# A change to a kernel

A Trainium2 kernel in Tile. Each change is traced through the code before it is run; then its result is given, and at the end why.

## The inputs

From the reference program:

~~~python
D_MODEL = 1024
BATCH = 1
SEQ = 1024
DEPTH = 1
D_MIX = D_MODEL
ATT_WIDTH = D_MIX // 2
SSD_WIDTH = D_MIX - ATT_WIDTH
HEAD_DIM = 64
N_Q_HEADS = ATT_WIDTH // HEAD_DIM
N_KV_HEADS = 2
Q_PER_KV = N_Q_HEADS // N_KV_HEADS
ROPE_AXIS_DIM = HEAD_DIM // 2
ROPE_THETA = 10000.0
Q_BLOCK = 128
GRID_W = 64
SSD_HEAD_DIM = 64
SSD_HEADS = SSD_WIDTH // SSD_HEAD_DIM
SSD_GROUPS = 2
HEADS_PER_GROUP = SSD_HEADS // SSD_GROUPS
D_STATE = 128
CONV_WIDTH = 5
CONV_CH = SSD_WIDTH + 2 * SSD_GROUPS * D_STATE
CHUNK = 128
N_DIRS = 2
D_FF = 2816
PLE_DIM = 256
N_NORMS = 4
ALPHA = (2.0 * DEPTH) ** 0.25
BETA = (8.0 * DEPTH) ** -0.25
SPLIT_SIZES = [N_Q_HEADS * HEAD_DIM, N_KV_HEADS * HEAD_DIM, N_KV_HEADS * HEAD_DIM,
               SSD_WIDTH, SSD_WIDTH, SSD_GROUPS * D_STATE, SSD_GROUPS * D_STATE,
               N_DIRS * SSD_HEADS]
IN_PROJ_WIDTH = sum(SPLIT_SIZES)
SPLIT_POINTS = [int(v) for v in np.cumsum(SPLIT_SIZES)[:-1]]
LN_EPS = 1e-5
RMS_EPS = 1e-6
~~~

The reference program's inputs, by name, type and shape:

~~~text
x: float32 [1, 1024, 1024]
p: float32 [1, 1, 1024, 256]
ln_g: float32 [1, 4, 1024]
ln_b: float32 [1, 4, 1024]
ffn1_w_in: float32 [1, 1024, 5632]
ffn1_w_out: float32 [1, 2816, 1024]
w_in: float32 [1, 1024, 2320]
q_norm: float32 [1, 64]
k_norm: float32 [1, 64]
conv_w: float32 [1, 5, 1024]
conv_b: float32 [1, 1024]
dt_bias: float32 [1, 2, 8]
a_log: float32 [1, 2, 8]
d_skip: float32 [1, 8]
ssd_norm: float32 [1, 512]
w_out: float32 [1, 1024, 1024]
ffn2_w_in: float32 [1, 1024, 5632]
ffn2_w_out: float32 [1, 2816, 1024]
ple_w: float32 [1, 256, 1024]
ple_gate_w: float32 [1, 1024, 1024]
ple_gate_b: float32 [1, 1024]
~~~

## The kernel

This version passes the check below. Parts that the changes do not touch are left out, as marked.

~~~python
import math
from contextlib import ExitStack, contextmanager
import numpy as np
import concourse.bass as bass
import concourse.tile as tile
from concourse import mybir
F32 = mybir.dt.float32
F32R = mybir.dt.float32r
BF16 = mybir.dt.bfloat16
AF = mybir.ActivationFunctionType
ALU = mybir.AluOpType
AX = mybir.AxisListType
PSUM = bass.MemoryType.PSUM
DRAM = bass.MemoryType.DRAM
P = 128
S = 1024
D = 1024
NT = S // P
KD = D // P
DFF = 2816
NF = DFF // P
NP = NF // 2
# ... lines 23 to 30 left out
class Layer:
    def __init__(self, ctx, tc, I, out):
        self.ctx, self.tc, self.nc, self.I, self.out = ctx, tc, tc.nc, I, out
# ... lines 34 to 38 left out
        self.ring = ctx.enter_context(tc.tile_pool(name="ring", bufs=10))
        self.xp = ctx.enter_context(tc.tile_pool(name="xp", bufs=1))
# ... lines 41 to 50 left out
    def in_order(self, *engines):
        cur = self.nc.cur_bb
        traced = cur.bb.instructions
        last = traced[-1]
        yield
        assert self.nc.cur_bb is cur
        start = next(k for k in reversed(range(len(traced))) if traced[k] is last) + 1
        dep = mybir.DependencyInfo(mybir.DependencyClass.NoSync, mybir.DependencyReason.DATA)
        before = {}
# ... lines 60 to 64 left out
    def last(self, engine):
        traced = self.nc.cur_bb.bb.instructions
        return next(i for i in reversed(traced) if i.engine == engine)
    def behind(self, engine):
        return self.tc.issue_after(self.last(engine))
# ... lines 70 to 72 left out
        self.rp = ctx.enter_context(self.tc.tile_pool(name="rawp", bufs=n, side="right"))
    def raw(self, src, n=1024):
        r = self.rp.tile([P, 1024], F32, name="raw")
        self.nc.sync.dma_start(out=r[:, :n], in_=src)
        return r
    def split(self, src, n=512, pool=None, eng=None):
        return self.split_into((pool or self.ring).tile([P, 2, 512], F32R, name="blk"), src, n, eng)
# ... lines 80 to 87 left out
    def wload(self, src, pool=None):
        r = self.raw(src)
        return [self.split(r[:, i * 512:(i + 1) * 512], pool=pool) for i in range(2)]
# ... lines 91 to 98 left out
        V = self.nc.vector
        t = self.small.tile([P, 16], F32, name="rs_t")[:, :n]
        V.tensor_tensor(out=t, in0=r, in1=r, op=ALU.mult)
        V.tensor_tensor(out=t, in0=t, in1=v, op=ALU.mult)
        V.tensor_scalar(out=t, in0=t, scalar1=-0.5, scalar2=1.5, op0=ALU.mult, op1=ALU.add)
        V.tensor_tensor(out=r, in0=r, in1=t, op=ALU.mult)
# ... lines 105 to 146 left out
        V = self.nc.vector
        mv, r, h, t, s, m = k[:, 0:2], *(k[:, i:i + 1] for i in range(3, 8))
        V.scalar_tensor_tensor(out=t, in0=r, scalar=h, in1=r, op0=ALU.mult, op1=ALU.mult)
        V.scalar_tensor_tensor(out=s, in0=t, scalar=1.5, in1=r, op0=ALU.add, op1=ALU.mult)
        V.scalar_tensor_tensor(out=m, in0=mv[:, 0:1], scalar=-1.0, in1=s, op0=ALU.mult, op1=ALU.mult)
    def ln_apply(self, a, k, gb, n=1):
        V = self.nc.vector
# ... lines 154 to 158 left out
        V.scalar_tensor_tensor(out=t, in0=r, scalar=h, in1=r, op0=ALU.mult, op1=ALU.mult)
        V.scalar_tensor_tensor(out=s, in0=t, scalar=1.5, in1=r, op0=ALU.add, op1=ALU.mult)
# ... lines 161 to 183 left out
    def put(self, X, name, k, c, src):
        self.put_later(X, name, k, c, src)()
    def put_later(self, X, name, k, c, src):
        hi, lo = X[name]
# ... lines 188 to 194 left out
    def mixed_sums(self, g, u, tmp, G):
        left, steps = self.mixed_steps(g, u, tmp, G)
        for do in steps:
            do()
        return left
    def mixed_steps(self, g, u, tmp, G):
        a11, a12, a21, a22 = g[:, :512], g[:, 512:], u[:, :512], u[:, 512:]
        s1, s2, s3, s4 = (tmp.tile([P, 512], F32, name=f"s{i + 1}") for i in range(4))
        return (s2, s1, s3, a22, s4), [
            lambda: G.tensor_tensor(out=s1, in0=a21, in1=a22, op=ALU.add),
            lambda: G.tensor_tensor(out=s2, in0=s1, in1=a11, op=ALU.subtract),
            lambda: G.tensor_tensor(out=s3, in0=a11, in1=a21, op=ALU.subtract),
            lambda: G.tensor_tensor(out=s4, in0=a12, in1=s2, op=ALU.subtract)]
    def gate_blocks(self, g):
        return [self.split(g[:, i * 512:(i + 1) * 512]) for i in range(2)]
    def ffn_first(self, X, tmp, sg, g):
        w = self.gate_blocks(g)
        p = [self.product(w[i], X[b]) for i, b in enumerate(("B11", "B21"))]
        return self.first_kept(sg, p)
    def first_kept(self, sg, p):
        self.nc.scalar.copy(out=sg[:, 512:], in_=p[0])
        return self.first_sum(sg, p)
    def first_sum(self, sg, p):
        self.nc.vector.tensor_tensor(out=sg[:, :512], in0=sg[:, 512:], in1=p[1], op=ALU.add)
        return sg[:, 512:], sg
    def right_sums(self, c, i, wo):
        nc, V = self.nc, self.nc.vector
        pool = c.enter_context(self.tc.tile_pool(name=f"wsum{i}", bufs=1))
        to = [self.dram.tile([4, P, 512], F32, name=f"wT{i}_{q}") for q in range(NP)]
        lo, hi = slice(0, 512), slice(512, 1024)
        made = []
        def store():
            for dst, src in made:
                nc.sync.dma_start(out=dst, in_=src)
            made.clear()
        def load(q):
            w1, w2 = (pool.tile([P, D], F32, name=n) for n in ("wr1", "wr2"))
            nc.sync.dma_start(out=w1, in_=wo[2 * q])
            nc.sync.dma_start(out=w2, in_=wo[2 * q + 1])
            return w1, w2, pool.tile([P, 512], F32, name="wt2")
        def sums(q, w1, w2, t):
            V.tensor_tensor(out=w1[:, lo], in0=w1[:, hi], in1=w1[:, lo], op=ALU.subtract)
            V.tensor_tensor(out=t, in0=w2[:, hi], in1=w1[:, lo], op=ALU.subtract)
            V.tensor_tensor(out=w1[:, hi], in0=w2[:, hi], in1=w1[:, hi], op=ALU.subtract)
            V.tensor_tensor(out=w2[:, lo], in0=w2[:, lo], in1=t, op=ALU.subtract)
            for k, src in enumerate((w1[:, lo], t, w1[:, hi], w2[:, lo])):
                made.append((to[q][k], src))
        tiles = {}
        def step(n):
            q = n // 2
            if n % 2:
                return sums(q, *tiles[q])
            with self.behind(mybir.EngineType.SP):
                store()
                if q < NP:
                    tiles[q] = load(q)
        return pool, to, [lambda n=n: step(n) for n in range(2 * NP + 1)]
    def left_factors(self, i, tmp):
        nc, V = self.nc, self.nc.vector
        hS = [self.dram.tile([7, P, 512], F32, name=f"hS{i}_{j}") for j in range(NP)]
        lo, hi = slice(0, 512), slice(512, 1024)
        even = []
        def store(f, h):
            def put(k, src):
                nc.sync.dma_start(out=hS[f // 2][k], in_=src)
            def combine(name, a, b, op=ALU.subtract):
                t = tmp.tile([P, 512], F32, name=name)
                V.tensor_tensor(out=t, in0=a, in1=b, op=op)
                return t
            if f % 2 == 0:
                put(0, h[:, lo])
                put(6, combine("h3", h[:, lo], h[:, hi]))
                even.append(h)
            else:
                e = even.pop()
                put(1, h[:, lo])
                put(3, h[:, hi])
                s1 = combine("h1", e[:, hi], h[:, hi], ALU.add)
                s2 = combine("h2", s1, e[:, lo])
                put(4, s1)
                put(2, s2)
                put(5, combine("h3", h[:, lo], s2))
        return hS, store
    def ffn_rest(self, X, tmp, to, blocks, p1, sg, between=(), G=None):
        between = list(between)
        nc = self.nc
        V, G, A = nc.vector, G or nc.gpsimd, nc.scalar
        b2, b1, b3, b22, b4 = blocks
        u2, u3, p5 = (tmp.tile([P, 512], F32, name=name) for name in ("u2", "u3", "p5"))
        V.tensor_tensor(out=u2, in0=p1, in1=self.product(b2, X["T2"]), op=ALU.add)
        if between:
            between.pop(0)()
        A.copy(out=p5, in_=self.product(b1, X["T1"]))
        if between:
            between.pop(0)()
        V.tensor_tensor(out=u3, in0=u2, in1=self.product(b3, X["T3"]), op=ALU.add)
        G.tensor_tensor(out=u2, in0=u2, in1=p5, op=ALU.add)
        G.tensor_tensor(out=p5, in0=u3, in1=p5, op=ALU.add)
        V.tensor_tensor(out=u3, in0=u3, in1=self.product(b22, X["T4"]), op=ALU.add)
        V.tensor_tensor(out=sg[:, 512:], in0=u2, in1=self.product(b4, X["B22"]), op=ALU.add)
        A.activation(out=sg, in_=sg, func=AF.Silu)
# ... lines 296 to 302 stand in the diff
            p1, sg = pre[f] if f < len(pre) else self.ffn_first(X, tmp, tmp.tile([P, S], F32, name="sg"), g)
            return (g, u, tmp), p1, sg
# ... lines 305 to 317 stand in the diff
    def slot(self):
        names = [f"x{j}{h}{u}" for h in range(2) for u in range(2) for j in "hl"]
        self.slots = (self.slots + 1) % 8
        return self.xp.tile([P, 4, 512], F32R, name=names[self.slots])
    def ring_raw(self, src):
        r = self.ring.tile([P, 1024], F32, name="blk")
        self.nc.sync.dma_start(out=r, in_=src)
        return r
    def ffn_strassen(self, c, hS, wo, wT, acc, load, affine, hooks, last):
        nc = self.nc
        V, A = nc.vector, nc.scalar
        mp = c.enter_context(self.tc.tile_pool(name="macc", bufs=1))
        scale = 0.5 / ALPHA
        lo, hi = slice(0, 512), slice(512, 1024)
        C = {"11": (0, lo), "12": (0, hi), "21": (4, lo), "22": (4, hi)}
        M = {}
        products = ((0, lambda j: wo[2 * j][:, lo], 1), (1, lambda j: wo[2 * j + 1][:, lo], "11"), (2, lambda j: wT[j][1], 6),
                    (4, lambda j: wT[j][0], 5), (5, lambda j: wo[2 * j + 1][:, hi], "12"), (3, lambda j: wT[j][3], "21"), (6, lambda j: wT[j][2], 7))
        raws, parts = {}, {}
        def fetch(n):
            (k, right, _), j = products[n // NP], n % NP
            raws[n] = self.ring.tile([P, 2, 512], F32, name="blk")
            nc.sync.dma_start(out=raws[n][:, 0], in_=hS[j][k])
            nc.sync.dma_start(out=raws[n][:, 1], in_=right(j))
        def split(n):
            r = raws.pop(n)
            b = parts[n] = self.slot().rearrange("p (b l) c -> p b l c", l=2)
            A.copy(out=b[:, :, 0], in_=r)
            self.lo(b[:, :, 1], r, b[:, :, 0])
        def quarter(to, q):
            t, m = C[to]
            return acc[t + q][:, m]
        def onto(out, ps, a):
            V.scalar_tensor_tensor(out=out, in0=ps, scalar=scale, in1=a, op0=ALU.mult, op1=ALU.add)
        def add(to, i, q):
            a = quarter(to, q)
            V.tensor_tensor(out=a, in0=a, in1=M[i][q], op=ALU.add)
        def evict(to, q, ps):
            if to == 1:
                A.activation(out=M[1][q], in_=ps, func=AF.Identity, scale=scale)
            elif to == 6:
                onto(M[1][q], ps, M[1][q])
            elif to == 5:
                onto(M[5][q], ps, M[1][q])
            else:
                for to in (to,) if to in C else ("21", "22"):
                    onto(quarter(to, q), ps, quarter(to, q))
        def behind(to):
            with self.behind(mybir.EngineType.SP):
                load(*C[to])
        adds = [[], [("11", 1)], [], [], [("12", 5), ("22", 5), ("21", 1)], [], []]
        loads = {(0, 5): "11", (1, 5): "12", (2, 5): "21", (3, 1): "22"}
        made_of = {1: ("11",), 2: ("12",), 3: ("21", "22")}
        n, fetched, made = 0, 0, 0
        for p, (_, _, to) in enumerate(products):
            if p == 0 or p == 3:
                i = 1 if p == 0 else 5
                M[i] = [mp.tile([P, 512], F32, name=f"M{i}{q}") for q in range(4)]
            ps = [self.pss() for _ in range(4)] if p % 2 else [b[:, q * 512:(q + 1) * 512] for b in (self.psb(), self.psb()) for q in range(2)]
            todo = [do for to in made_of.get(p, ()) for do in affine(*C[to])]
            todo += [lambda a=(t, i, q): add(*a) for t, i in adds[p] for q in range(4)]
            for j in range(NP):
                while fetched < min(n + 9, NP * len(products)):
                    fetch(fetched)
                    fetched += 1
                while made < min(n + 6, NP * len(products)):
                    split(made)
                    made += 1
                if (p, j) in loads:
                    behind(loads[p, j])
                for work in hooks.get((p, j), ()):
                    work()
                b = parts.pop(n)
# ... lines 391 to 400 left out
            with self.in_order(mybir.EngineType.DVE):
                for q in range(4):
                    evict(to, q, ps[q])
                    if p == len(products) - 1:
                        last(q)
    def ffn_y(self, c, i, x, hS, wo, wT, weights, after=None, xln=None):
# ... lines 407 to 409 left out
        pools = [c.enter_context(tc.tile_pool(name=f"acc{i}{side}", bufs=1, side=side)) for side in ("right", "left")]
# ... lines 411 to 422 left out
        self.slots = -1
        def in_other(src):
            r = self.ring_raw(src)
            blocks.extend(self.split(r[:, k * 512:(k + 1) * 512], pool=other) for k in range(2))
# ... lines 427 to 439 left out
                t = count["turn"]
                norm(t + 1)
                if t % 4 == 0:
                    new.append([[self.slot() for _ in "hl"] for u in range(2)])
                self.to_xT(acc[t], new, t, t < 4)
                count["turn"] += 1
        hooks = {(2 + k // 2, 2 + 5 * (k % 2)): [lambda w=w: in_other(w)] for k, w in enumerate(weights)}
        def tables():
            with self.behind(mybir.EngineType.SP):
                lnp.extend(self.load_ln(i, tp, ("s1", "s2")))
        hooks[1, 7] = [tables]
        for t in range(4):
            hooks[5, 2 + 2 * t] = [lambda t=t: stats.append(self.ln_stats(acc[t]))]
            hooks[5, 3 + 2 * t] = [lambda t=t: norm(t + 1)]
            hooks[6, NP - 4 + t] = [lambda t=t: turn(t + 1)]
        def last(q):
            stats.append(self.ln_stats(acc[4 + q]))
            if q:
                norm(4 + q + q // 3)
        with ExitStack() as c2:
            if xln is not None:
                xgb = self.load_ln(xln, c2.enter_context(tc.tile_pool(name="xgb", bufs=1, side="right")))
            self.ffn_strassen(c2, hS, wo, wT, acc, load, affine, hooks, last)
        self.rp = c.enter_context(tc.tile_pool(name=f"rawy{i}", bufs=2))
        return acc, new, blocks, tp, turn
    def begin(self, pool, tmp, spare):
        nc, I = self.nc, self.I
        V, A = nc.vector, nc.scalar
        self.eD = self.dram.tile([NT, P, D], F32, name="eD")
        a = slice(0, 512)
        first = [pool.tile([P, 4, 512], F32, name=f"xET4{j}") for j in "hl"]
        first = [t[:, k] for t in first for k in range(4)]
        todo = []
        kept = [where.tile([P, 4, 512], F32, name=name) for where, name in ((self.xp, "xh10"), (self.xp, "xl10"), (pool, "xET3h"), (self.xp, "xl11"))]
        def loaded(src):
            r, b = first.pop(0), self.ring.tile([P, 2, 512], F32R, name="blk")
            nc.sync.dma_start(out=r, in_=src)
            todo.append((b, r))
            return b
        def ple_unit(i, t, n):
            c = slice((t % 4) * P, (t % 4 + 1) * P)
            o = self.pss()
            self.mm3(o, [((pT[t // 4][k][:, 0, c], pT[t // 4][k][:, 1, c]), (we[n][k][:, 0], we[n][k][:, 1])) for k in range(2)])
            e = kept[i // 4][:, i % 4]
            A.copy(out=e, in_=o)
            with self.behind(mybir.EngineType.SP):
                nc.sync.dma_start(out=self.eD[t][:, n * 512:(n + 1) * 512], in_=e)
        pT, we = [[], []], [[], []]
        def load_p(h, k):
            pT[h].append(loaded(I["pT"][:, k, h * 512:(h + 1) * 512]))
        def load_e(n, k):
            we[n].append(loaded(I["we"][n][:, k * 512:(k + 1) * 512]))
        for k in range(2):
            load_p(0, k)
            load_e(0, k)
        for load in (load_e, load_p):
            for k in range(2):
                load(1, k)
        nc.sync.dma_start(out=self.ident, in_=I["ident"])
        raws = []
        for k in range(4):
            for src in (I["xT"][:, k], I["xT"][:, k + 4]):
                i = len(raws)
                if i < 7:
                    r = self.rp.tile([P, D], F32, name="raw") if i < 5 else spare.tile([P, D], F32, name=f"wr{i - 4}")
                    nc.sync.dma_start(out=r, in_=src)
                    raws.append((r[:, :512], r[:, 512:]))
                else:
                    raws.append([tmp.tile([P, 512], F32, name=n) for n in ("h1", "h2")])
                    for j, r in enumerate(raws[-1]):
                        nc.sync.dma_start(out=r, in_=src[:, j * 512:(j + 1) * 512])
        sg = [tmp.tile([P, S], F32, name="sg") for f in range(3)]
# ... lines 512 to 517 stand in the diff
            self.split_into(b, r)
        X = dict(B11=self.unit(0, 0), B21=self.unit(0, 1))
        def rest(n):
            return [pool.tile([P, 4, 512], F32R, name=f"xE{n}{j}") for j in "hl"]
        X["T2"] = rest("T2")
        def put(name, k, src):
            return lambda: self.put(X, name, k, a, src)
        def less(out, x, y):
            return lambda: V.tensor_tensor(out=out, in0=x, in1=y, op=ALU.subtract)
        w = {}
        def left(f, i):
            def do():
                w[f, i] = self.split(sg[f][:, i * 512:(i + 1) * 512])
            return do
        def sum1(k):
            return [less(r11[k], r12[k], r11[k]), less(s[k], r22[k], r11[k])]
        def staggered(first, then):
            return first(0) + sum((first(k + 1) + then(k) for k in range(3)), []) + then(3)
        def b11(k):
            return [put("B11", k, r11[k])]
        def b21(k):
            return [put("B21", k, r21[k])]
        def t2(k):
            return [put("T2", k, s[k])]
        def sum4(k):
            return [less(r21[k], r21[k], s[k])]
        beside = [[], b11(0) + b21(0), [], b11(1) + b21(1) + sum1(0), [], b11(2) + b21(2) + sum1(1), b11(3) + b21(3) + sum1(2), sum1(3),
                  t2(0) + sum4(0), t2(1) + sum4(1), t2(2) + sum4(2), t2(3) + sum4(3), [left(0, 0), left(0, 1)], [left(1, 0), left(1, 1)], [], []]
        units = [(t, n) for u in range(2) for n in range(2) for t in range(u * 4, u * 4 + 4)]
        for i, ((t, n), work) in enumerate(zip(units, beside)):
            ple_unit(i, t, n)
            for do in work:
                do()
        work = []
        X["T1"], X["T3"], X["T4"] = self.unit(1, 0), rest("T3"), rest("T4")
        a11, a12, a21, a22 = (gu[:, i, j * 512:(j + 1) * 512] for i in range(2) for j in range(2))
        m = [tmp.tile([P, 512], F32, name=f"s{k + 1}") for k in range(4)]
        blocks0 = []
        def block(src):
            return lambda: blocks0.append(self.split(src))
        work += [lambda: V.tensor_tensor(out=m[0], in0=a21, in1=a22, op=ALU.add), less(m[1], m[0], a11), block(m[1]), block(m[0])]
        work += [put("T1", k, r11[k]) for k in range(4)] + [left(2, 0), left(2, 1), less(m[2], a11, a21)]
        work += staggered(lambda k: [less(r12[k], r22[k], r12[k])], lambda k: [put("T3", k, r12[k])])
        work += [block(m[2]), less(m[3], a12, m[1])]
        work += [put("T4", k, r21[k]) for k in range(4)]
        work += [block(a22), block(m[3])]
        X["B22"] = None
        def b22(k):
            def do():
# ... lines 567 to 573 stand in the diff
            p = [self.product(w[f, i], X[b]) for i, b in enumerate(("B11", "B21"))]
            for _ in range(n):
                work.pop(0)()
            A.copy(out=p1, in_=p[0])
            V.tensor_tensor(out=sg[f][:, :512], in0=p1, in1=p[1], op=ALU.add)
# ... lines 579 to 585 stand in the diff
        V = vpool.tile([P, NT, NKV, 2, HD], F32R, name="V")
        pool = c.enter_context(tc.tile_pool(name="qk", bufs=1))
        K = pool.tile([P, NKV, 2, S], F32R, name="K")
        Q = pool.tile([P, NQ, S], F32R, name="Q")
        self.qkv = (Q, K, V)
        self.dt = self.decays.tile([P, NT, 16], F32, name="dt")
        with ExitStack() as c2:
            self.qkv_part(c2, xT)
        with ExitStack() as c2:
            self.xn_pool, wk = (c2.enter_context(tc.tile_pool(name=n, bufs=2)) for n in ("xturn", "xwork"))
            prep = self.ssd_prep(c2.enter_context(tc.tile_pool(name="prep", bufs=1)))
            self.xbc_part(c2, wk, xT, prep)
    def bcast(self, pool, name, key, n):
        t = pool.tile([P, n], F32, name=name)
        self.nc.sync.dma_start(out=t, in_=self.I[key].broadcast_to([P, n]))
        return t
    def kv_weights(self, part):
        if part == 0:
            self.wkv = []
        for k in ((0,), (3, 6))[part]:
            n = min(3, KD - k)
            r = self.raw(self.I["wkv"][:, k * 272:(k + n) * 272], n * 272)
            self.wkv += [self.split(r[:, i * 272:(i + 1) * 272], 272) for i in range(n)]
    def kv(self, t, xT):
        ps = self.pss()
        prs = []
        for k, x in enumerate(self.tok(xT, t)):
            w = self.wkv[k][:, :, :272]
            prs.append((x, (w[:, 0], w[:, 1])))
        self.mm3(ps[:, :272], prs)
        return ps
    def q_weights(self):
        self.wq = [b for i in range(4) for b in self.wload(self.I["wq"][i])]
    def qq(self, t, xT):
        ps = self.pss()
        prs = []
        for k, x in enumerate(self.tok(xT, t)):
            w = self.wq[k]
            prs.append((x, (w[:, 0], w[:, 1])))
        self.mm3(ps, prs)
        return ps
    def qkv_part(self, c, xT):
        nc, tc, I = self.nc, self.tc, self.I
        Q, K, V = self.qkv
        tabs = c.enter_context(tc.tile_pool(name="tabs", bufs=1))
        wk = c.enter_context(tc.tile_pool(name="qwork", bufs=2))
        cs = tabs.tile([P, NT, HD], F32, name="cs")
        sn = tabs.tile([P, NT, HD], F32, name="sn")
        nc.sync.dma_start(out=cs, in_=I["cs"])
        nc.sync.dma_start(out=sn, in_=I["sn"])
        dtb = self.bcast(tabs, "dtb", "dt_bias", 16)
        T = {}
        def tables(nm, scale):
            w = self.bcast(tabs, f"w_{nm}", f"{nm}n", HD)
            ws = self.bcast(tabs, f"ws_{nm}", f"{nm}ns", HD)
            T1 = tabs.tile([P, NT, HD], F32, name="T1")
            T2 = tabs.tile([P, NT, HD], F32, name="T2")
            for t_, a, b in ((T1, cs, w), (T2, sn, ws)):
                nc.vector.scalar_tensor_tensor(out=t_, in0=a, scalar=scale, in1=b.unsqueeze(1).broadcast_to([P, NT, HD]), op0=ALU.mult, op1=ALU.mult)
            T[nm] = (T1, T2)
        def norm(ps, nh):
            v = ps.rearrange("p (h d) -> p h d", d=HD)
            sq = wk.tile([P, nh, HD], F32, name="sq")
            nc.scalar.activation(out=sq, in_=v, func=AF.Square)
            ss = self.small.tile([P, 16], F32, name="ss")[:, :nh]
            nc.vector.reduce_sum(ss, sq, axis=AX.X)
            nc.vector.tensor_scalar(out=ss, in0=ss, scalar1=1.0 / HD, scalar2=RMS_EPS, op0=ALU.mult, op1=ALU.add)
            r = self.small.tile([P, 16], F32, name="qr")[:, :nh]
            nc.gpsimd.tensor_tensor(out=r, in0=ss, in1=self.mhalf[:, :nh], op=ALU.pow)
            return v, nh, sq, ss, r
        def rope(v, nh, m, ss, r, nm, t):
            self.newton(r, ss, nh)
            qn = wk.tile([P, nh, HD], F32, name="qn")
# ... lines 659 to 740 left out
    def xbc_part(self, c, wk, xT, prep):
        nc, tc, I = self.nc, self.tc, self.I
# ... lines 743 to 747 left out
        self.bcT = self.dram.tile([P, 4, S], F32, name="bcT")
# ... lines 749 to 757 left out
        for j in range(8):
            a = wk.tile([P, S], F32, name="conv", bufs=3)
            if j < 7:
                ps = self.x0 if j == 0 else self.xbc_gemm(j, xT, 2 if j > 1 else 0)
                conv(j, a, ps, 0, S, 0, S, True)
                nc.scalar.activation(out=a, in_=a, func=AF.Silu)
            else:
# ... lines 765 to 773 left out
                conv(j, a, p1, 512, 512, 512, S, True)
                conv(j, a, p0, 0, 512, 512, S, False)
# ... lines 776 to 808 left out
    def z_last(self, xT, aside):
        nc, V = self.nc, self.nc.vector
# ... lines 811 to 822 left out
        aside += [one_more, *(lambda m=slice(i * P, (i + 1) * P): invert(m) for i in range(4)), silu]
    def ssd_prep(self, wk):
        nc, tc, I = self.nc, self.tc, self.I
        V = nc.vector
        N16 = NT * 16
        def tmp(nm, dt=F32):
# ... lines 829 to 831 left out
        V.tensor_scalar(out=m, in0=x, scalar1=-1.0, scalar2=None, op0=ALU.mult)
        V.tensor_tensor(out=u, in0=m, in1=x, op=ALU.max)
        nc.scalar.activation(out=u, in_=u, func=AF.Exp, scale=-1.0)
        V.tensor_scalar(out=den, in0=u, scalar1=2.0, scalar2=None, op0=ALU.add)
        V.reciprocal(den, den)
        V.tensor_tensor(out=z, in0=u, in1=den, op=ALU.mult)
        V.tensor_tensor(out=z2, in0=z, in1=z, op=ALU.mult)
        V.tensor_scalar(out=p, in0=z2, scalar1=1.0 / 19, scalar2=None, op0=ALU.mult)
        for d in (17, 15, 13, 11, 9, 7, 5, 3):
            V.scalar_tensor_tensor(out=p, in0=p, scalar=1.0 / d, in1=z2, op0=ALU.add, op1=ALU.mult)
        V.scalar_tensor_tensor(out=p, in0=p, scalar=1.0, in1=z, op0=ALU.add, op1=ALU.mult)
        V.tensor_scalar(out=m, in0=x, scalar1=0.0, scalar2=None, op0=ALU.max)
        V.scalar_tensor_tensor(out=x, in0=p, scalar=2.0, in1=m, op0=ALU.mult, op1=ALU.add)
        A = self.bcast(wk, "pa", "a_log", 16)
# ... lines 846 to 874 left out
        V.tensor_tensor(out=self.sdt, in0=self.sdt, in1=self.dt, op=ALU.mult)
# ... lines 876 to 883 left out
        V.tensor_tensor(out=FT[1], in0=FT[0], in1=pl[0:64, 0:256].rearrange("p (d l) -> p d l", d=2), op=ALU.subtract)
# ... lines 885 to 892 left out
    def attention(self, c, mixT, aside, begin):
        nc, tc = self.nc, self.tc
        Q, K, V = self.qkv
        pp = c.enter_context(tc.tile_pool(name="prob", bufs=2))
        ev = c.enter_context(tc.tile_pool(name="attev", bufs=1))
# ... lines 898 to 900 left out
        def scores(i):
            qh, hp, hh = units[i // 4]
            qt, h = i % 4, hp * 2 + hh
            if qt == 0:
                if hh == 0:
                    st[qh, hp] = dict(
                        raw=ev.tile([P, 512], F32, name="a_raw", bufs=2),
# ... lines 908 to 917 left out
        def softmax(i, ps):
# ... lines 919 to 921 left out
            nc.vector.tensor_reduce(out=nm, in_=ps, axis=AX.X, op=ALU.max, negate=True)
            pr = pp.tile([P, S], F32, name="pr")
# ... lines 924 to 940 left out
        def values(u, part):
# ... lines 942 to 954 left out
            raw, rsum = st[qh, hp]["raw"], st[qh, hp]["rsum"]
            tmp = ev.tile([64, 512], F32, name="a_tmp")
            nc.scalar.copy(out=tmp, in_=po[64:128])
            nc.vector.tensor_tensor(out=raw[hh * 64:(hh + 1) * 64], in0=po[0:64], in1=tmp, op=ALU.add)
            if hh:
# ... lines 960 to 963 left out
                st["norm"] = (qh, hp, rx, raw)
        def normalise():
            if "norm" not in st:
                return
            qh, hp, rx, raw = st.pop("norm")
# ... lines 969 to 971 left out
            nc.vector.tensor_tensor(out=raw, in0=raw, in1=R, op=ALU.mult)
            hi, lo = (x[:, hp] for x in mixT[qh][0])
            nc.gpsimd.tensor_copy(hi, raw)
            nc.gpsimd.tensor_tensor(out=lo, in0=raw, in1=hi.bitcast(F32), op=ALU.subtract)
        n = 4 * len(units)
        for i in range(n + 8):
# ... lines 978 to 985 left out
            if i == 1:
                begin()
            for a in los:
                self.lo(*a)
            if i >= 8 and aside:
                with self.behind(mybir.EngineType.Activation), self.behind(mybir.EngineType.DVE):
                    aside.pop(0)()
# ... lines 993 to 1034 left out
    def ssd_tables(self, pool):
        nc, I, V = self.nc, self.I, self.nc.vector
        G = nc.gpsimd
# ... lines 1038 to 1044 left out
        for d in range(2):
            G.memset(LT[d], 0.0)
            G.memset(LT[d][32 * d:32 * d + 3], 1.0)
            for i in range(3):
                nc.sync.dma_start(out=LT[d][32 * d + 3 + 8 * i:32 * d + 11 + 8 * i], in_=self.sc[1][d, i].rearrange("c h l -> h c l"))
        for b in range(2):
            G.memset(self.RT[b], 0.0)
# ... lines 1052 to 1063 left out
        V = nc.vector
# ... lines 1065 to 1129 left out
        V = nc.vector
# ... lines 1131 to 1152 left out
        waiting = []
# ... lines 1154 to 1186 left out
        for n in ns:
            m = slice(n * 512, (n + 1) * 512)
            ps = self.pss()
            self.mm3(ps, [(x, (w[n][:, 0], w[n][:, 1])) for x, w in zip(self.tok(mixT, t, range(half * 4, half * 4 + 4)), wm)])
            nc.vector.scalar_tensor_tensor(out=a[:, m], in0=ps, scalar=1.0 / ALPHA, in1=a[:, m], op0=ALU.mult, op1=ALU.add)
    def gate(self, c, xT, turn, acc, wg, lnp):
        nc, tc, I = self.nc, self.tc, self.I
        wk = c.enter_context(tc.tile_pool(name="gwork", bufs=2))
        one = c.enter_context(tc.tile_pool(name="gone", bufs=1))
        gb = self.bcast(one, "gb", "ple_gate_b", D)
        for k in range(4):
            wg += self.wload(I["wg"][1, k])
        waiting = []
        for t in range(NT):
            e = wk.tile([P, D], F32, name="ge")
            nc.sync.dma_start(out=e, in_=self.eD[t])
            blocks = [(0, 512), (512, 512)] if t < NT - 1 else [(0, 512), (512, 256), (768, 256)]
            for b, (start, size) in enumerate(blocks):
                m, cut = slice(start, start + size), slice(start % 512, start % 512 + size)
                n = start // 512
                ps = self.pss()[:, :size]
                self.mm3(ps, [(x, (w[:, 0, cut], w[:, 1, cut])) for x, w in zip(self.tok(xT, t), wg[n * 8:n * 8 + 8])])
                if b == 1:
                    turn(t + 4)
                s = wk.tile([P, 512], F32, name="gs")[:, :size]
                nc.vector.tensor_tensor(out=s, in0=ps, in1=gb[:, m], op=ALU.add)
                nc.scalar.activation(out=s, in_=s, func=AF.Sigmoid)
                nc.vector.tensor_tensor(out=s, in0=s, in1=e[:, m], op=ALU.mult)
                nc.vector.scalar_tensor_tensor(out=acc[t][:, m], in0=s, scalar=1.0 / ALPHA, in1=acc[t][:, m], op0=ALU.mult, op1=ALU.add)
            stats = self.ln_stats(acc[t], blocks[-1][1])
            if waiting:
                waiting.pop()()
            def apply(t=t, stats=stats):
                o = self.out[t * P:(t + 1) * P, :]
                self.ln_apply(*stats, lnp, 2 if t == NT - 1 else 1)
                for m in (slice(0, 512), slice(512, 1024)):
                    nc.sync.dma_start(out=o[:, m], in_=acc[t][:, m])
            waiting.append(apply)
        waiting.pop()()
    def dump(self, name, ap):
        if name in self.I.get("_dbg", {}):
            self.nc.sync.dma_start(out=self.I["_dbg"][name], in_=ap)
    def ffn_work(self, c, i):
        tc = self.tc
        one = c.enter_context(tc.tile_pool(name=f"fw{i}", bufs=1))
        out = c.enter_context(tc.tile_pool(name=f"fo{i}", bufs=4))
        class Work:
            def more(self):
                self.rest = c.enter_context(tc.tile_pool(name=f"fx{i}", bufs=1))
            def all(self):
                self.left = c.enter_context(tc.tile_pool(name=f"fl{i}", bufs=1))
            def tile(self, shape, dt, name):
                if name == "sg":
                    return out.tile(shape, dt, name=name)
                if name in ("h1", "h2"):
                    return self.left.tile(shape, dt, name=name)
                if name in ("u2", "u3", "p5", "h3"):
                    return self.rest.tile(shape, dt, name=name)
                return one.tile(shape, dt, name=name)
        return Work()
    def run(self):
        nc, tc, I = self.nc, self.tc, self.I
        stop = I.get("_stop", 99)
        pad = self.ctx.enter_context(tc.tile_pool(name="pad", bufs=1, side="right"))
        nc.gpsimd.memset(pad.tile([P, 8], F32, name="pad"), 0.0)
        rctx = ExitStack()
        self.open_raw(rctx, 5)
        y0 = self.dram.tile([NT, P, D], F32, name="y0")
        with ExitStack() as c:
            pool = c.enter_context(tc.tile_pool(name="xE", bufs=1))
            tmp = self.ffn_work(c, 0)
            tmp.more()
            tmp.all()
# ... lines 1260 to 1269 stand in the diff
                nc.sync.dma_start(out=y0[t], in_=a)
                if stop == 1:
                    nc.sync.dma_start(out=self.out[t * P:(t + 1) * P, :], in_=a)
            _, xT, self.wz, _, turn = self.ffn_y(c, 0, lambda t: I["x"][t * P:(t + 1) * P, :], hS, I["wo1"], wT, [I["wz"][k] for k in range(4)], after)
            self.z_part(c, xT, turn, lambda t: self.q_weights() if t == 3 else None)
            self.pop(8)
        rctx.close()
        if stop == 1:
            return
        self.open_raw(rctx, 2)
        dctx = ExitStack()
        self.decays = dctx.enter_context(tc.tile_pool(name="decays", bufs=1))
        tables = dctx.enter_context(tc.tile_pool(name="srows", bufs=1))
        with ExitStack() as c:
            self.in_proj(c, xT)
            rctx.close()
            with self.behind(mybir.EngineType.SP):
                tabs = self.ssd_tables(tables)
            blocks0, aside = [], []
            def begin():
                self.z_last(xT, aside)
                early = [self.ring_raw(I["wm"][k]) for k in range(4)]
                aside.extend(tabs)
                aside.extend(lambda i=i, r=r: blocks0.append(self.split(r[:, i * 512:(i + 1) * 512])) for i in range(2) for r in early)
            mixT = [[self.unit(h, 0)] for h in range(2)]
            with ExitStack() as c2:
                self.attention(c2, mixT, aside, begin)
        self.open_raw(rctx, 2)
        y1 = self.dram.tile([NT, P, D], F32, name="y1")
        y2 = self.dram.tile([NT, P, D], F32, name="y2")
        self.yd = self.dram.tile([NT, P, 512], F32, name="yd")
        wm = [[], []]
        def weights(half):
            if half:
                blocks = []
                for i in range(2):
                    for k in (4, 6):
                        r = self.rp.tile([P, 1024], F32, name="raw")
                        halves = [r[:, j * 512:(j + 1) * 512] for j in range(2)]
                        for j, h in enumerate(halves):
                            nc.sync.dma_start(out=h, in_=I["wm"][k + j, :, i * 512:(i + 1) * 512])
                        blocks += [self.split(h) for h in halves]
            else:
                blocks = blocks0
            wm[half].extend(zip(blocks[:4], blocks[4:]))
        def attention_half(t, a):
            nc.sync.dma_start(out=a, in_=y0[t])
            self.out_proj(t, 0, wm[0], mixT, a)
        sctx = ExitStack()
        late = sctx.enter_context(tc.tile_pool(name="slate", bufs=2))
        self.ld = sctx.enter_context(tc.tile_pool(name="sload", bufs=4))
        loaded = {}
        with ExitStack() as c:
            def spilled(t):
                a = self.accr.tile([P, D], F32, name="accr")
                attention_half(t, a)
                nc.sync.dma_start(out=y1[t], in_=a)
            weights(0)
            for h in range(2):
                mixT[h].append(self.unit(h, 1))
            self.ssd_right(c, loaded, {i: lambda t=t: spilled(t) for t, i in enumerate((0, 1, 8))})
        rctx.close()
        actx = ExitStack()
        ap = actx.enter_context(tc.tile_pool(name="acc1", bufs=8, side="right"))
        self.open_raw(rctx, 2)
        gT, bT = (self.const.tile([P, KD], F32, name=n) for n in ("gT", "bT"))
        for dst, name in ((gT, "ln1_gT"), (bT, "ln1_bT")):
            nc.sync.dma_start(out=dst, in_=I[name])
        acc = {}
        def resident(t):
            acc[t] = ap.tile([P, D], F32, name="acc1")
            attention_half(t, acc[t])
            if t == NT - 1:
# ... lines 1343 to 1360 left out
        def mixed(t):
# ... lines 1362 to 1375 left out
        with ExitStack() as c:
            fillers = [lambda t=t: resident(t) for t in range(3, NT)] + [lambda t=t: mixed(t) for t in range(3)]
            self.ssd_left(c, loaded, late, mixT, fillers + [lambda: mixed(3), lambda: (flip(0), mixed(4))])
# ... lines 1379 to 1381 left out
        with ExitStack() as xc:
            pool = xc.enter_context(tc.tile_pool(name="xE", bufs=1))
            X = {n: [pool.tile([P, 4, 512], F32R, name=f"xE{n}{j}") for j in "hl"] for n in ("T1", "T2", "T3")}
            X["B11"], X["B21"], X["B22"] = self.unit(0, 0), self.unit(0, 1), self.unit(1, 0)
# ... lines 1386 to 1393 left out
            sgs = [tmp.tile([P, S], F32, name="sg") for f in range(4)]
            for f in (1, 2, 3):
                w(f, 0, sgs[f])
            def put(name, t, src, n=1):
                return self.put_later(X, name, slice(0, 4), slice((t % 4) * P, (t % 4 + n) * P), src)
# ... lines 1399 to 1403 left out
            class Sums:
# ... lines 1405 to 1420 left out
                def last(s):
                    return put("B22", s.t, s.a22)
            def in_turn(steps):
                waiting = None
                for step in steps:
# ... lines 1426 to 1435 left out
            def first(w, mid=None):
                p = [self.product(w[0], X["B11"])]
                if mid:
                    mid()
                return p + [self.product(w[1], X["B21"])]
            flip(2)
            blocks0 = {}
            pre = []
            X["T4"] = self.unit(1, 1)
            def left_block(i):
                blocks0[i], do = self.split_later(left[i])
                return do
            with self.in_order(mybir.EngineType.Activation, mybir.EngineType.DVE):
                left, sums = self.mixed_steps(g0, u0, tmp, V)
                later(*sums[:2])
                plain(0)
                later(*sums[2:])
# ... lines 1453 to 1488 left out
                pre.append(self.first_kept(sgs[0], p0))
# ... lines 1490 to 1506 left out
                pre.append(self.first_sum(sgs[1], p1))
# ... lines 1508 to 1511 left out
                pre.append(self.first_kept(sgs[2], p2))
                left_block(2)()
                pre.append(self.first_kept(sgs[3], p3))
                in_turn([s[t].four for t in range(4, NT)])
                left_block(4)()
                g1, u1 = w(1, 0), w(1, 1)
                left, sums = self.mixed_steps(g1, u1, tmp, V)
                later(*sums[:2])
                in_turn([s[t].last for t in range(4, NT)])
                later(*sums[2:])
            blocks0 = [blocks0[i] for i in range(5)]
            hS, store = self.left_factors(1, tmp)
            self.ffn_rest(X, tmp, lambda h: store(0, h), blocks0, *pre[0], G=V)
# ... lines 1525 to 1527 left out
            _, wT, steps = self.right_sums(xc, 1, I["wo2"])
            self.ffn_h(X, I["wi2"], tmp, store, pre, 1, steps, raws=(g1, u1), mixed=left)
# ... lines 1530 to 1534 left out
def layer_kernel(tc, I, out):
    with ExitStack() as ctx:
        layer = Layer(ctx, tc, I, out)
        with layer.in_order(mybir.EngineType.PE):
            layer.run()
def host_arrays(inputs):
    f = {k: np.asarray(v, np.float32) if np.asarray(v).dtype == np.float32 else np.asarray(v) for k, v in inputs.items()}
    c = np.ascontiguousarray
    A = {}
    x = f["x"][0]
    A["x"] = c(x)
    A["xT"] = c(x.T.reshape(KD, P, S).transpose(1, 0, 2))
    A["pT"] = c(f["p"][0, 0].T.reshape(2, P, S).transpose(1, 0, 2))
# ... lines 1548 to 1551 left out
    for i in (1, 2):
        w = f[f"ffn{i}_w_in"][0]
        A[f"wi{i}"] = c(w.reshape(KD, P, 2, NF, P).transpose(3, 2, 1, 0, 4).reshape(NF, 2, P, KD * P))
        A[f"wo{i}"] = c(f[f"ffn{i}_w_out"][0].reshape(NF, P, D))
# ... lines 1556 to 1597 left out
    t = np.arange(S)
# ... lines 1599 to 1604 left out
def kernel(**inputs):
# ... lines 1606 to 1608 left out
    arrays, I = {}, {}
    for name, a in host_arrays(inputs).items():
        arrays[f"in_{name}_dram"] = a
        I[name] = nc.dram_tensor(f"in_{name}_dram", a.shape, mybir.dt.from_np(a.dtype), kind="ExternalInput").ap()
    out = nc.dram_tensor("out_0_dram", (S, D), F32, kind="ExternalOutput").ap()
# ... lines 1614 to 1616 left out
    return r.results[0]["out_0_dram"].reshape(1, S, D)
~~~

## The check

Each version is built for the chip and then run in the instruction-level simulator with its race detector on. The run must end, and the outputs must be finite and agree with the reference within bounds. A version can fail by a data race, a semaphore race, a deadlock, NaN or inf, wrong values, a read of memory that it has not written, or a refusal by the build. The simulator fills memory that was never written with NaN and refuses most reads of bytes that still belong to an earlier tile. Tile gives a tile its slot at its first write; tiles of one tag take their slots in the order in which the code first writes them, while other ready work may be reordered; a deadlock over slots is found when the kernel is built.

## Change 1, to the kernel above

~~~diff
--- before.py
+++ after.py
@@ -296,7 +296,7 @@
         V.tensor_tensor(out=sg[:, :512], in0=sg[:, :512], in1=u3, op=ALU.mult)
         V.tensor_tensor(out=sg[:, 512:], in0=sg[:, 512:], in1=p5, op=ALU.mult)
         to(sg)
-    def ffn_h(self, X, wi, tmp, store, pre=(), done=0, aside=None, mark=None, raws=(), mixed=None):
+    def ffn_h(self, X, wi, tmp, store, pre=(), done=0, aside=None, raws=(), mixed=None, G1=None):
         nc = self.nc
         def first(f):
             g, u = raws if f == done and raws else (self.raw(wi[f, 0]), self.raw(wi[f, 1]))
@@ -305,13 +305,10 @@
         prev = None
         for f in range(done, NF + 1):
             s = first(f) if f < NF else None
-            if f == done and mark:
-                with self.tc.issue_after(mark):
-                    mixed = self.mixed_sums(*s[0], self.nc.vector)
             self.pop(2)
             if prev:
                 left = mixed if f == done + 1 and mixed else self.mixed_sums(*prev[0], self.nc.gpsimd)
-                self.ffn_rest(X, tmp, lambda h: store(f - 1, h), [self.split(b) for b in left], *prev[1:], G=nc.vector if f == NF else None)
+                self.ffn_rest(X, tmp, lambda h: store(f - 1, h), [b() if callable(b) else self.split(b) for b in left], *prev[1:], G=nc.vector if f == NF else G1 if f == done + 1 else None)
             for _ in range(0 if f < 4 or not aside else 2 if f % 4 == 0 and f > 4 else 1):
                 aside.pop(0)()
             prev = s
@@ -512,6 +509,9 @@
         gu = self.xp.tile([P, 4, 512], F32, name="xh11").rearrange("p (a b) c -> p a (b c)", b=2)
         for dst, f, j in ((sg[0], 0, 0), (sg[1], 1, 0), (gu[:, 0], 0, 0), (gu[:, 1], 0, 1), (sg[2], 2, 0)):
             nc.sync.dma_start(out=dst, in_=I["wi1"][f, j])
+        u1 = tmp.tile([P, S], F32, name="sg")
+        nc.sync.dma_start(out=u1, in_=I["wi1"][1, 1])
+        g1 = self.raw(I["wi1"][1, 0])
         (r11, r12), (r21, r22) = ([[r[j] for r in raws[i::2]] for j in range(2)] for i in range(2))
         s = [tmp.tile([P, 512], F32, name=f"s{k + 1}") for k in range(4)]
         for b, r in todo:
@@ -567,7 +567,12 @@
                 X["B22"] = X["B22"] or self.unit(1, 1)
                 self.put(X, "B22", k, a, r22[k])
             return do
-        work += [b22(k) for k in range(4)]
+        left1, sums1 = self.mixed_steps(g1, u1, tmp, V)
+        blocks1 = list(left1)
+        def block1():
+            b = self.split(left1[0])
+            blocks1[0] = lambda: b
+        work += sums1[:2] + [b22(k) for k in range(4)] + [block1] + sums1[2:]
         pre = []
         for f, n in enumerate((5, 6, 7)):
             p1 = sg[f][:, 512:]
@@ -579,7 +584,7 @@
             pre.append((p1, sg[f]))
         for do in work:
             do()
-        return X, pre, blocks0
+        return X, pre, blocks0, (g1, u1), blocks1
     def in_proj(self, c, xT):
         nc, tc, I = self.nc, self.tc, self.I
         vpool = c.enter_context(tc.tile_pool(name="qkv", bufs=1))
@@ -1260,10 +1265,9 @@
             hS, store = self.left_factors(0, tmp)
             wpool, wT, steps = self.right_sums(c, 0, I["wo1"])
             with self.in_order(mybir.EngineType.Activation, mybir.EngineType.DVE):
-                X, pre, blocks0 = self.begin(pool, tmp, wpool)
-            mark = self.last(mybir.EngineType.DVE)
+                X, pre, blocks0, raws1, blocks1 = self.begin(pool, tmp, wpool)
             self.ffn_rest(X, tmp, lambda h: store(0, h), blocks0, *pre[0], G=nc.vector)
-            self.ffn_h(X, I["wi1"], tmp, store, pre, 1, steps, mark)
+            self.ffn_h(X, I["wi1"], tmp, store, pre, 1, steps, raws1, blocks1, nc.vector)
         with ExitStack() as c:
             rctx.close()
             def after(t, a):
~~~

### Trace

1. The hunks in order.
 - `ffn_h` signature: `mark` leaves, `G1=None` arrives after `mixed`.
 - `ffn_h` loop: the `mark` block goes. Left blocks may now be callables, and `G1` is the engine at `f == done + 1`.
 - `begin`, loads: `u1` takes an "sg" tile. `g1 = self.raw(...)` takes a "raw" tile and adds a DMA on the sync queue, before the `ple_unit` calls.
 - `begin`, `work`: `mixed_steps(g1, u1, tmp, V)` takes s1 to s4 again, and `block1` takes a ring block. The list grows by 5.
 - `begin` returns two more values.
 - `run`: unpacks five values, drops `mark`, and passes `raws1, blocks1, nc.vector`.

2. Arguments. The call `self.ffn_h(X, I["wi1"], tmp, store, pre, 1, steps, raws1, blocks1, nc.vector)` binds pre, done=1, aside=steps, raws=raws1, mixed=blocks1, G1=vector. The second layer's call passes `raws=(g1, u1), mixed=left` by keyword, and G1 stays None. At f=1, `raws if f == done and raws` hands out g1 and u1 in place of new loads. At f=2 = done+1, `mixed` is blocks1: entry 0 is a lambda that returns the split block, and the other four are views that are split there. The binding is sound.

3. "sg" slots. The pool `fo0` has `bufs=4` and `begin` already takes three, so u1 is the fourth and has a free slot. The next "sg" is at f=3. By then iteration f=2 has run `store(1, h)`, which pops tile 0 from `even` and reads it for the last time. The a22 half of u1 is split in the same iteration. So the fifth tile finds a release that precedes it in trace order. This closes.

4. Tags s1 to s4, bufs 1. `m` uses s1 to s4 for f=0, and the blocks of m[0] to m[3] all stand in `work` before `sums1[:2]`. New s1 and s2 follow `block(m[0])` and `block(m[1])`; new s3 and s4 follow `block(m[2])` and `block(m[3])`. Readers come first, so this closes.

5. Ring, bufs 10. `work` was 4+4+3+8+2+4+2+4 = 31 entries and is now 36. The loop pops 5+6+7 = 18, so `block1` runs after all three products. The six `w` blocks have had their last reader by then, leaving five of blocks0 plus one. This closes. The sums run on VectorE with all operands in SBUF, which is legal.

6. "raw" slots. `self.open_raw(rctx, 5)` gives the pool `bufs=n`, so 5. In `begin`, `self.rp.tile([P, D], F32, name="raw") if i < 5` takes all five: raws[0] is xT block 0, raws[1] is 4, raws[2] is 1, raws[3] is 5, raws[4] is 2. No other raw is open yet. The new `g1 = self.raw(I["wi1"][1, 0])` is the sixth, so its DMA, which is its first write, must wait for one of these five to be released. When is the first release?

7. Last readers of the five, from the printed lists. Even i become `r11, r12`, odd i become `r21, r22`.
 - raws[0] holds r11[0] and r12[0]. r11[0] is read by `put("T1", 0, r11[0])`, r12[0] by `put("T3", 0, r12[0])`.
 - raws[2] and raws[4] are alike for k=1 and k=2, each read by T1 and T3 puts.
 - raws[1] and raws[3] hold r21 and r22 for k=0 and k=1. They are read by `put("T4", ...)` and `b22(k)`, later in the same list.
 
 So raws[0], [2] and [4] cannot be released before their T1 puts run. raws[1] and raws[3] are freed only after the T4 and B22 puts, which stand behind T1 in a list traced under `in_order(Activation, DVE)`.

8. What do the T1 puts need? `X["T1"]` is `self.unit(1, 0)`. `unit` is left out, but `begin` names `(self.xp, "xh10"), (self.xp, "xl10")` as the first two `kept` tiles, and `slot` spells the xp tags as `x{j}{h}{u}`, so unit (1,0) is the pair xh10/xl10. `xp` has `bufs=1`. The first write of T1 therefore waits until kept[0] and kept[1] are released.

9. Who reads kept[0] and kept[1] last? `ple_unit` copies the product into `e = kept[i // 4][:, i % 4]` for i = 0 to 7 and stores it by
 `with self.behind(mybir.EngineType.SP): nc.sync.dma_start(out=self.eD[t][...], in_=e)`.
 Those eight stores are the last readers. `behind(SP)` is `issue_after(self.last(SP))`, an edge from the latest traced SP instruction.

10. Which SP instruction is latest at i=0? After the `wi1` loads into sg and gu come u1's DMA and then g1's DMA. The lines down to the first `ple_unit` allocate, split and define functions; the splits of `todo` are of tiles already loaded. So the store for i=0 is placed behind g1's DMA on the SP queue, i=1 behind i=0, and so on.

11. Could the stores go ahead while g1 waits? The edge is an order on the issuing engine, so no store is issued before the g1 load. Nor does a wait in the DMA engines help: the Trainium skill's page "DMA: Bandwidth & Descriptors" states that DMA engines do not wait on semaphores, and that the wait happens on the issuing sequencer before dispatch. A g1 load waiting for its slot thus holds the eD stores tied behind it.

12. The cycle. The g1 load waits for a raw slot. The earliest raw release needs a T1 put. A T1 put needs xh10 and xl10 free. Those need the eD stores of units 0 to 7, and those stand behind the g1 load. No edge in it depends on timing: each is a slot count, a read or an explicit issue edge. Before the change the latest SP instruction there was the sg[2] load, which needs no slot held by T1.

13. Does another slot break it? raws[5] and raws[6] come from `spare`, under tags wr1 and wr2, and the last from `tmp`, under h1 and h2, so they do not serve the tag "raw". u1 alone, on "sg", would not have blocked. Only g1 closes the loop.

14. Weighing: the arguments, the sg count, the s tags and the ring close. The g1 load in front of the eD stores is a circular wait on every schedule, over slots, so it is expected to be met when the kernel is built, before any value is computed. Forecast: deadlock.

Verdict before the run: it deadlocks (chance of passing: 4 in 100).

### Result

The version deadlocked.

~~~text
DeadlockException: Deadlock detected!
Tile raw_180 (needed by I-181, InstDMACopy from kernel.py::76) is waiting for a slot of tag 'raw' (without tag= or offset=, a tile's tag is its name) of pool 'rawp' (bufs=5); all of that tag's slots are held by raw_151, raw_153, raw_155, raw_157, raw_159.
Tile xh10_400 (needed by I-448, InstTensorCopy from kernel.py::188) is waiting for a slot of tag 'xh10' (without tag= or offset=, a tile's tag is its name) of pool 'xp' (bufs=1); all of that tag's slots are held by xh10_130.
If the tiles on a line above must be live at the same time, raise bufs= for their tag or give some of them another tag.
  line 1618, in kernel: with tile.TileContext(nc, schedule_with_timeline_sim=True) as tc:
~~~

## Trying a fix

Step 12 found this fault. `raw_180`, written by I-181, is g1's load, with `raw_151` to `raw_159` as the five holders; `xh10_400`, needed by I-448, is the T1 pair's high half, kept out by `xh10_130`, which is kept[0]. The repair must trace g1's load after all eD stores.

~~~diff
--- before.py
+++ after.py
@@ -512,5 +512,4 @@
         u1 = tmp.tile([P, S], F32, name="sg")
         nc.sync.dma_start(out=u1, in_=I["wi1"][1, 1])
-        g1 = self.raw(I["wi1"][1, 0])
         (r11, r12), (r21, r22) = ([[r[j] for r in raws[i::2]] for j in range(2)] for i in range(2))
         s = [tmp.tile([P, 512], F32, name=f"s{k + 1}") for k in range(4)]
@@ -568,4 +567,5 @@
                 self.put(X, "B22", k, a, r22[k])
             return do
+        g1 = self.raw(I["wi1"][1, 0])
         left1, sums1 = self.mixed_steps(g1, u1, tmp, V)
         blocks1 = list(left1)
~~~

With the load below the `ple_unit` loop, the first eD store stands behind u1's load, which has a free sg slot. T1 and T3 can then be written, and `raws[0]` is released before `sums1` first reads g1 on the ordered VectorE queue. Later SP work does not feed those puts. The remaining risk is a hidden slot wait at f=2 or f=3, in the ring or sg, where the printed counts close; left-out helpers keep some doubt. Chance of passing: 85 in 100.

The patched version passed the check.

The run confirms that the patch cures the deadlock; the patched version was not run on a chip. It keeps u1's early load and the sums, and gives up issuing g1's load ahead of `ple_unit`. The sentence "The repair must trace g1's load after all eD stores" is too strong: `kept[i // 4]` ties units 0 to 11 to T1 and T3, and raws[0] needs no more than those. The printed code shows no second place to mend.

## Why change 1 failed

The deciding rule is in the code: "raw" has five slots, xh10 has one, and `self.behind(mybir.EngineType.SP)` ties each eD store to the latest traced SP instruction. A load that waits for a slot may not stand in front of stores on which that slot's release depends. Before the change, the load in front of them was sg[2]'s, which had a free slot, and f=1's "raw" loads were traced after `begin`.

On a chip. The build stops while the instructions are being ordered, so no program exists and nothing reaches a chip.

The trace in hindsight. The forecast was right, and steps 6 to 12 decide it.

On step 5's ring count: the entries before `sums1` number 4, 4, 3, 8, 2, 4, 2, so the 18 pops end inside the staggered T3 group with two blocks of `blocks0` made; the other three are made before `block1` runs, and its own block is then the sixth.

Step 8 rested on `unit`, which is left out; the message's second line bears it out. Step 3's forecast on the "sg" slots is supported by the patched version, which keeps the `u1` load where the change put it.

To carry over. When a load is moved ahead in a kernel that ties later DMAs to the latest instruction of a queue, count the live tiles of its tag. If they hold every slot, check that at least one of them can be released without a DMA tied behind that load.
